# A change to a kernel

A Trainium2 kernel in Tile for eight cores. Each change is traced through the code before it is run; then its result is given, and at the end why.

## The inputs

From the reference program:

~~~python
D_MODEL = 1024
BATCH = 1
SEQ = 512
DEPTH = 2
GRID_W = 64
CTX_LEN = 256
EPS = 1e-6
N_MOD = 6
A_GROUPS = 4
A_GROUP_DIM = 128
A_WIDTH = A_GROUPS * A_GROUP_DIM
CHUNK = 128
N_Q_HEADS = 4
N_KV_HEADS = 2
HEAD_DIM = 128
Q_BLOCK = 128
ROPE_THETA = 10000.0
B_WIDTH = N_Q_HEADS * HEAD_DIM
KV_WIDTH = N_KV_HEADS * HEAD_DIM
AB_IN = 2 * A_WIDTH + B_WIDTH + 2 * KV_WIDTH
AB_OUT = A_WIDTH + B_WIDTH
D_RNN = 1280
RNN_BLOCK = 128
N_RNN_BLOCKS = D_RNN // RNN_BLOCK
CONV_W = 4
RG_C = 8.0
PEER_HEADS = 8
N_KEYS = 128
N_EXPERTS = N_KEYS * N_KEYS
PEER_TOPK = 16
D_KEY = 256
TOKEN_BLOCK = 128
N_EVEN = (DEPTH + 1) // 2
N_ODD = DEPTH // 2
kernel_name = 'hybrid_gmlp_gqa_rglru_peer_trunk'
~~~

The reference program's inputs, by name, type and shape, before any split over the cores:

~~~text
x: bfloat16 [1, 512, 1024]
c: bfloat16 [1, 1024]
ctx: bfloat16 [1, 256, 1024]
c_ctx: bfloat16 [1024]
mod_w: bfloat16 [2, 1024, 6144]
mod_b: bfloat16 [2, 6144]
norm1_g: bfloat16 [2, 1024]
norm2_g: bfloat16 [2, 1024]
ab_w_in: bfloat16 [1, 1024, 2048]
gmlp_norm_g: bfloat16 [1, 512]
gmlp_ws: bfloat16 [1, 4, 128, 128]
gmlp_bs: bfloat16 [1, 4, 128]
q_norm_g: bfloat16 [1, 128]
k_norm_g: bfloat16 [1, 128]
ab_w_out: bfloat16 [1, 1024, 1024]
rg_w_in: bfloat16 [1, 1024, 2560]
rg_conv_w: bfloat16 [1, 4, 1280]
rg_conv_b: bfloat16 [1, 1280]
rg_wa: bfloat16 [1, 2, 10, 128, 128]
rg_ba: bfloat16 [1, 2, 1280]
rg_wx: bfloat16 [1, 2, 10, 128, 128]
rg_bx: bfloat16 [1, 2, 1280]
rg_lambda: bfloat16 [1, 2, 1280]
rg_w_out: bfloat16 [1, 1280, 1024]
peer_wq: bfloat16 [2, 1024, 2048]
peer_keys: bfloat16 [2, 8, 2, 128, 128]
peer_u: bfloat16 [2, 16384, 1024]
peer_v: bfloat16 [2, 16384, 1024]
final_norm_g: bfloat16 [1024]
~~~

## The kernel

This version passes the check below. Parts that the changes do not touch are left out, as marked.

~~~python
import numpy as np
import concourse.bass as bass
from concourse import mybir
from concourse.masks import make_identity
from concourse.kernels.custom_comms import mesh
BF = mybir.dt.bfloat16
HF = mybir.dt.float16
F32 = mybir.dt.float32
I32 = mybir.dt.int32
A = mybir.ActivationFunctionType
O = mybir.AluOpType
X = mybir.AxisListType.X
ET = mybir.EngineType
G8 = [list(range(8))]
# ... lines 15 to 21 stand in the diff
    return {
        "mod_w": (None, None, c8),
        "mod_b": (None, c8),
        "gmlp_norm_g": (None, c4),
        "gmlp_ws": (None, c4, None, None),
        "gmlp_bs": (None, c4, None),
        "peer_u": (None, c8, None),
        "peer_v": (None, c8, None),
    }
def rope_table():
    n = np.arange(512)
    inv = (np.float32(10000.0) ** (-np.arange(32, dtype=np.float32) / np.float32(32))).astype(np.float32)
    ang = np.stack([(n // 64).astype(np.float32)[:, None] * inv, (n % 64).astype(np.float32)[:, None] * inv], 1).reshape(512, 64)
    return np.concatenate([np.cos(ang), np.sin(ang)], 1).astype(np.float32)
class Norm:
    def __init__(self, o, t0, n, Am, Bm, segs, name):
        self.o, self.t0, self.n, self.Am, self.Bm, self.segs = o, t0, n, Am, Bm, segs
        self.sq = o.t([128, 8, n], BF, "sq", tag="sq%d" % (t0 > 0))
        self.xa = o.t([128, 8, n], F32, "xa", tag="xa%d" % (t0 > 0))
        self.h = o.t([128, 8, n], HF, name, tag="hown%d" % (t0 > 0))
    def piece(self, q):
# ... lines 43 to 45 left out
        nc.scalar.activation(self.sq[:, k4, :], xv, A.Square)
        for (a, b, c) in self.segs:
            nc.vector.tensor_tensor(out=self.xa[:, k4, a:b], in0=xv[:, :, a:b], in1=self.Am[:, k4, c:c + 1].broadcast_to((128, 4, b - a)), op=O.mult)
    def end(self):
        o, nc, n = self.o, self.o.nc, self.n
        ps = o.pu([128, n])
        for k in range(8):
            nc.tensor.matmul(ps[:], o.ones[:], self.sq[:, k, :], start=k == 0, stop=k == 7)
        rs = o.t([128, 96], F32, "nr", tag="nr")[:, 0:n]
        nc.scalar.activation(rs, ps[:], A.Sqrt, bias=o.epsT[:], scale=1.0 / 1024)
# ... lines 56 to 60 left out
        for q in range(2):
            k4 = slice(4 * q, 4 * q + 4)
            nc.vector.tensor_tensor(out=self.xa[:, k4, :], in0=self.xa[:, k4, :], in1=r4, op=O.mult)
            for (a, b, c) in self.segs:
                (nc.vector if q else nc.gpsimd).tensor_tensor(out=self.h[:, k4, a:b], in0=self.xa[:, k4, a:b], in1=self.Bm[:, k4, c:c + 1].broadcast_to((128, 4, b - a)), op=O.add)
        return self.h
class FinalNorm:
    def __init__(self, o, t0, g):
        self.o, self.t0, self.g = o, t0, g
        self.sq = o.t([128, 8, 32], BF, "sq", tag="sq%d" % (t0 > 0))
        self.xa = o.t([128, 8, 32], BF, "xa", tag="xa%d" % (t0 > 0))
        self.pT = {}
    def piece(self, q):
# ... lines 74 to 77 left out
        nc.scalar.activation(self.sq[:, k4, :], xv, A.Square)
    def flip(self, q):
        o, nc = self.o, self.o.nc
        self.pT[q] = o.pw([32, 4, 128], BF)
        for k in range(4):
            nc.tensor.transpose(self.pT[q][:, k, :], self.xa[:, 4 * q + k, :], o.ident[:])
    def end(self):
        o, nc = self.o, self.o.nc
        self.flip(0)
        ps = o.pu([32, 1])
        for k in range(8):
            nc.tensor.matmul(ps[:], self.sq[:, k, :], o.ones[:, 0:1], start=k == 0, stop=k == 7)
        self.flip(1)
        rs = o.t([32, 1], F32, "nf", tag="nf")
        nc.scalar.activation(rs[:], ps[:], A.Sqrt, bias=o.epsT[0:32], scale=1.0 / 1024)
        nc.vector.reciprocal(rs[:], rs[:])
        fo = o.t([32, 8, 128], BF, "fo", tag="fo")
        nc.scalar.activation(fo[:, 0:4, :], self.pT[0][:], A.Copy, scale=rs[:])
        nc.vector.tensor_scalar(out=fo[:, 4:8, :], in0=self.pT[1][:], scalar1=rs[:], scalar2=None, op0=O.mult)
        return fo
class K:
    def __init__(self, tc, ins, out):
        self.tc, self.nc, self.ins, self.out = tc, tc.nc, ins, out
    def t(self, shape, dt, name, tag=None, bufs=1):
        return self.sb.tile(shape, dt, name=name, tag=tag or name, bufs=bufs)
    def f(self, shape, dt, name, tag=None, bufs=1):
        return self.ph.tile(shape, dt, name=name, tag=tag or name, bufs=bufs)
    def phase(self, name):
        return self.tc.tile_pool(name=name, bufs=1, reuse_waits="tile")
    def pu(self, shape, dt=F32, name="pu"):
        return self.pp.tile(shape, dt, name=name, tag="pu", bufs=4)
    def pw(self, shape, dt=F32, name="pw"):
        return self.pp.tile(shape, dt, name=name, tag="pw", bufs=2)
    def run(self):
        tc = self.tc
        with tc.tile_pool(name="sb", bufs=1) as sb, tc.tile_pool(name="pp", bufs=1, space=bass.MemoryType.PSUM) as pp:
            self.sb, self.pp = sb, pp
            self.bg = []
            self.after = None
            with self.phase("m0") as self.ph:
                with tc.manual_schedule(engines={ET.SP}):
# ... lines 119 to 123 left out
                with tc.manual_schedule(engines={ET.PE, ET.Activation, ET.DVE}):
                    part = self.bgstart(3)
                    h2 = self.norms[0].end()
# ... lines 127 to 129 left out
                    self.table(A.Gelu_apprx_tanh, self.root)
            with self.phase("p0") as self.ph:
                self.peer(0, 96, [(0, 64, 0), (64, 96, 1)], h2, self.mixer1_weights)
            with self.phase("m1") as self.ph:
                with tc.manual_schedule(engines={ET.PE, ET.Activation, ET.DVE, ET.SP}):
                    self.mixer1()
                    h2 = self.norms[0].end()
                    for i in range(4):
                        self.bgrun(1, "av"[i % 2])
                    self.table(A.Gelu_apprx_tanh, self.root)
            with self.phase("p1") as self.ph:
                self.peer(1, 64, [(0, 64, 0)], h2, lambda T3: None)
    def table(self, func, src=None):
        d = self.t([128, 1], F32, "dum", tag="dum")
        self.nc.scalar.activation(d[:], self.epsT[:] if src is None else src, func, scale=0.0)
    def bgrun(self, n, eng=None):
        for _ in range(min(n, len(self.bg))):
            self.bg.pop(0)()(eng)
    def bgstart(self, n):
        return [self.bg.pop(0)() for _ in range(n)]
    def consts(self):
        nc, ins = self.nc, self.ins
        sp = nc.sync
# ... lines 153 to 155 left out
        cst = self.f([128, 2, 8], BF, "cst")
        sp.dma_start(out=cst[:, 0, :], in_=ins["c"][0].rearrange("(p k) -> p k", p=128))
        sp.dma_start(out=cst[:, 1, :], in_=ins["c_ctx"][:].rearrange("(p k) -> p k", p=128))
        nc.scalar.activation(cT[:].rearrange("p k c -> p c k"), cst[:], A.Silu)
        self.table(A.Sqrt, cT[:, 0, 0:1])
        self.sil = cT
        modw0 = self.load_modw(0, "hall")
        pid = sp.partition_id()
        self.pid = sp.snap(pid)
# ... lines 165 to 171 stand in the diff
        nc.scalar.dma_start(out=sv[16:32, :], in_=ins["norm2_g"][:].rearrange("l (k p) -> (l k) p", p=128))
        nc.scalar.dma_start(out=sv[32:40, :], in_=ins["final_norm_g"][:].rearrange("(k p) -> k p", p=128))
        nc.scalar.dma_start(out=sv[40:52, :], in_=ins["mod_b"][:].rearrange("l (k p) -> (l k) p", p=128))
        nc.scalar.dma_start(out=sv[52:53, :], in_=ins["gmlp_bs"][0])
        srcs = [("x", hf * 256), ("x", hf * 256 + 128), ("c", hf * 128), ("x", 256 - hf * 256), ("x", 384 - hf * 256), ("c", 128 - hf * 128)]
        xs = self.f([128, 6, 1024], BF, "xs")
        self.xs = xs
        for i, (w, off) in enumerate(srcs):
            src = ins["x"] if w == "x" else ins["ctx"]
            sp.dma_start(out=xs[:, i, :], in_=src[0, ds(off, 128), :])
        d = nc.inline_tensor(rope_table(), name="rope")
        trig = self.f([128, 4, 2, 2, 32], F32, "trig")
        gb = self.f([128, 3, 128], BF, "gb")
        self.gb = gb
        ident = self.t([128, 128], BF, "ident")
        make_identity(nc, ident[:])
        self.ident = ident
        identh = self.t([128, 128], HF, "identh")
        nc.vector.tensor_copy(identh[:], ident[:])
        self.identh = identh
        ones = self.t([128, 128], BF, "ones")
        nc.vector.memset(ones[:], 1.0)
        self.ones = ones
        ps = self.pu([128, 53], BF)
        nc.tensor.transpose(ps[:], sv[:], ident[0:53, 0:53])
# ... lines 197 to 200 left out
        w = self.t([128, 8, 640], BF, "w_in0", tag="w_in")
        nc.gpsimd.tensor_copy(w[0:1, 0, 0:640:128], self.mloc[0:1, 0:5, 0])
        cols = [(1024, self.g), (1536, self.kv), (1792, self.kv), (0, self.g), (512, self.g)]
        def tables():
            for j, off in enumerate((hf * 256, 256 - hf * 256)):
                sp.dma_start(out=trig[:, 2 * j:2 * j + 2].rearrange("p i c a f -> p i (c a f)"), in_=d[ds(off, 256), :].rearrange("(i p) c -> p i c", p=128))
            sp.dma_start(out=gb[:, 0, :], in_=ins["q_norm_g"][0:1, :].broadcast_to((128, 128)))
            sp.dma_start(out=gb[:, 1, :], in_=ins["k_norm_g"][0:1, :].broadcast_to((128, 128)))
            sp.dma_start(out=gb[:, 2, :], in_=ins["gmlp_norm_g"][0:1, :].broadcast_to((128, 128)))
        for j, (base, idx) in enumerate(cols):
            if j == 4:
                tables()
            sp.dma_start(out=w[:, :, j * 128:(j + 1) * 128],
                         in_=ins["ab_w_in"][0, :, ds(idx * 128 + base, 128)].rearrange("(k p) n -> p k n", p=128))
        self.w_in0 = w
        wsr = self.f([128, 128], BF, "wsr")
        nc.gpsimd.tensor_copy(wsr[0:1, 0:1], self.mloc[0:1, 0, 0:1])
        sp.dma_start(out=wsr[:], in_=ins["gmlp_ws"][0, 0])
# ... lines 219 to 226 left out
        for slot, (i, q) in enumerate(((0, 0), (0, 1), (1, 0), (1, 1), (2, 1), (3, 1))):
            for c, tab, g in ((0, self.ropeC, g4), (1, self.ropeS, gw)):
                nc.gpsimd.tensor_tensor(out=tab[:, slot], in0=trig[:, i, c].unsqueeze(2).broadcast_to((128, 2, 2, 32)), in1=g[:, q], op=O.mult)
        xo = self.f([96, 1024], BF, "xo", tag="xo")
        nc.gpsimd.tensor_copy(xo[0:96, 0:1], self.mloc[0:96, 0, 0:1])
        for h in range(2):
            sp.dma_start(out=xo[32 * h:32 * h + 32, :], in_=ins["x"][0, ds(self.pid * 32 + 256 * h, 32), :])
            sp.dma_start(out=xo[64 + 16 * h:80 + 16 * h, :], in_=ins["ctx"][0, ds(self.pid * 16 + 128 * h, 16), :])
        self.xo = xo
        self.xT = self.t([128, 8, 96], F32, "xT")
    def late_consts(self):
        nc, ins = self.nc, self.ins
        sp = nc.sync
        wo = self.f([128, 8, 1024], BF, "w_out0")
        nc.gpsimd.tensor_copy(wo[0:1, 0, 0:1], self.modt[0:1, 0, 0:1])
        sp.dma_start(out=wo[:], in_=ins["ab_w_out"][0].rearrange("(k p) n -> p k n", p=128))
        self.w_out0 = wo
        io = np.arange(128, dtype=np.int32)
        iod = nc.inline_tensor(io.reshape(1, 128), name="iota_i")
        self.iotaI = self.t([128, 128], I32, "iotaI")
        sp.dma_start(out=self.iotaI[:], in_=iod[0:1, :].broadcast_to((128, 128)))
        self.iotaF = self.t([128, 128, TC], HF, "iotaF")
        nc.gpsimd.tensor_copy(self.iotaF[:], self.iotaI[:, 0:128].unsqueeze(2).broadcast_to((128, 128, TC)))
# ... lines 250 to 263 stand in the diff
        nc.tensor.transpose(ps[:], self.wsr[:], self.ident[:])
        self.wsT = self.f([128, 128], BF, "wsT")
        nc.scalar.copy(self.wsT[:], ps[:])
    def x_transpose(self):
        nc = self.nc
        ps = self.pu([128, 8, 96], BF)
        for k in range(8):
            nc.tensor.transpose(ps[:, k, :], self.xo[:, k * 128:(k + 1) * 128], self.ident[0:96, 0:96])
        nc.scalar.copy(self.xT[:], ps[:])
    def load_modw(self, l, tag):
        w = self.t([128, 8, 768], BF, "modw", tag=tag)
        self.nc.sync.dma_start(out=w[:], in_=self.ins["mod_w"][l].rearrange("(p k) n -> p k n", p=128))
        return w
    def mod_mm(self, l, mw):
        nc = self.nc
        ps = self.pu([128, 6, 2])
# ... lines 280 to 284 left out
        nc.vector.tensor_tensor(out=ml[:], in0=ps[:], in1=b, op=O.add)
# ... lines 286 to 291 left out
        for a, sc, row in ((a1, 1, 8 * l), (a2, 4, 16 + 8 * l)):
            gn = self.svT[:, row:row + 8].unsqueeze(2).broadcast_to((128, 8, 2))
            nc.vector.scalar_tensor_tensor(out=a[:], in0=m[:, 8 * sc:8 * sc + 8, :], scalar=1.0, in1=gn, op0=O.add, op1=O.mult)
        self.modm[l] = dict(A1=a1[:], B1=m[:, 0:8, :], g1=m[:, 16:24, :], A2=a2[:], B2=m[:, 24:32, :], g2=m[:, 40:48, :])
    def mixer0(self):
        nc = self.nc
        xs, ident, M = self.xs, self.ident, self.modm[0]
        ss = self.f([128, 7], F32, "xss")
        rs = self.f([128, 6], F32, "xrs")
        D = self.f([128, 6, 128], HF, "D", tag="kb")
        junks = self.f([128, 2, 1024], BF, "junks", tag="kn")
        with self.tc.manual_schedule(engines={ET.DVE, ET.Activation}):
            def square(i, c, lo, hi, e):
# ... lines 305 to 307 left out
                else:
                    nc.scalar.activation(junks[:, 0, lo:hi], x, A.Square, accum_out=ss[:, c:c + 1])
            def roots(a, b):
                nc.scalar.activation(rs[:, a:b], ss[:, a:b], A.Sqrt, bias=self.epsT[:], scale=1.0 / 1024)
# ... lines 312 to 324 left out
            nc.vector.tensor_tensor(out=ss[:, 5:6], in0=ss[:, 5:6], in1=ss[:, 6:7], op=O.add)
# ... lines 326 to 328 left out
        for k in range(8):
            if k % 2:
                pl, pc = self.pu([128, 4, 128]), self.pu([128, 2, 128])
            else:
                p = self.pw([128, 6, 128])
                pl, pc = p[:, 0:4, :], p[:, 4:6, :]
            for i, o in enumerate((pl[:, 0, :], pl[:, 1, :], pc[:, 0, :], pl[:, 2, :], pl[:, 3, :], pc[:, 1, :])):
                nc.tensor.matmul(o, xs[:, i, k * 128:(k + 1) * 128], D[:, i, :], start=True, stop=True)
            o = hT[:, k, :].rearrange("p (a b) -> p a b", a=2)
            for c, sl, ps in ((0, slice(0, 256), pl), (1, slice(256, 384), pc)):
                a, bb = M["A1"][:, k, c:c + 1], M["B1"][:, k, c:c + 1]
                ps = ps[:].rearrange("p (a i) t -> p a (i t)", a=2) if k % 2 else ps.rearrange("p (a i) t -> p a (i t)", a=2)
                if (k + c) % 2 == 0:
                    nc.scalar.activation(o[:, :, sl], ps, A.Identity, bias=bb, scale=a)
                else:
                    nc.vector.tensor_scalar(out=o[:, :, sl], in0=ps, scalar1=a, scalar2=bb, op0=O.mult, op1=O.add)
        self.table(A.Gelu_apprx_tanh, hT[:, 7, 256:257])
# ... lines 346 to 353 left out
        def square(src, c):
            junk = self.f([128, 128], BF, "junk", tag="junk")
            nc.scalar.activation(junk[:], src, A.Square, accum_out=st[:, c:c + 1])
        def roots(a, b):
            nc.scalar.activation(st[:, a:b], st[:, a:b], A.Sqrt, bias=self.epsT[:], scale=1.0 / 128)
# ... lines 359 to 374 left out
        for i in range(6):
            own = i < 3
# ... lines 377 to 379 left out
            c0, n = (0, 512) if own else (128, 256)
# ... lines 381 to 412 left out
        ps = heads([1, 3, 5, 0, 2, 4])
# ... lines 414 to 416 left out
        ps = heads([6, 7, 8])
        self.bgrun(1)
        nc.vector.tensor_copy(kT[:, 0:3, :], ps[:])
        send = self.f([128, 8, 2, 48], HF, "send0")
# ... lines 421 to 425 left out
        def softmax(qi):
# ... lines 427 to 439 left out
            P = self.f([128, 768], HF, "P", tag="P", bufs=2) if qi < 2 else self.f([128, 256], HF, "Pc", tag="rt", bufs=4)
            nc.scalar.activation(P[:, 0:nk], S[:, 0:nk], A.Exp, bias=mx[:, 1:2], scale=sc, accum_out=mx[:, 2:3])
            Ps.append((qi, P, nk, mx))
        def divide(qi):
            _, P, nk, mx = Ps[qi]
            nc.vector.reciprocal(mx[:, 3:4], mx[:, 2:3])
            nc.vector.tensor_scalar(out=P[:, 0:nk], in0=P[:, 0:nk], scalar1=mx[:, 3:4], scalar2=None, op0=O.mult)
        def flip(qi):
            _, P, nk, _ = Ps[qi]
# ... lines 449 to 500 left out
        recv = self.f([128, 8, 96], HF, "recv0")
# ... lines 502 to 510 left out
        for half in range(2):
# ... lines 512 to 525 left out
    def resid(self, ps, half, n, gate, segs, t0=0):
# ... lines 527 to 535 left out
    def peer_weights(self, l, parts=("u", "q")):
        nc, ins = self.nc, self.ins
        sp = nc.sync
        if "u" in parts:
# ... lines 540 to 544 left out
            after = {0: 8, 1: 9, 2: 10, 4: 11, 5: 12, 6: 13, 7: 14, 11: 15} if l == 0 else {e: e + 4 for e in range(12)}
# ... lines 546 to 554 left out
            def step(e):
                def go():
                    ur = urs.pop(e)
                    ps = self.pu([128, 8, 128], BF)
                    for k in range(8):
                        tr = nc.tensor.transpose(ps[:, k, :], ur[:, k * 128:(k + 1) * 128], self.ident[:])
                        if self.after is not None:
                            self.tc.add_manual_dep(tr.ins, self.after.ins.name, mybir.DependencyInfo(mybir.DependencyClass.Sync, mybir.DependencyReason.DATA), reason="behind the scans")
# ... lines 563 to 575 left out
        if "q" in parts:
# ... lines 577 to 588 left out
            keysT = self.t([128, 16, 128], BF, "keysT", tag="keysT")
            self.wq, self.keysT = wq, keysT
            def keys(b):
                def go():
                    ps = self.pu([128, 8, 128], BF)
                    for j in range(8):
                        nc.tensor.transpose(ps[:, j, :], kraw[:, 8 * b + j, :], self.ident[:])
                    return lambda eng=None: nc.scalar.copy(keysT[:].rearrange("p c (a b) -> p b c a", a=8)[:, 8 * b:8 * b + 8], ps[:].rearrange("p b (c a) -> p b c a", a=8))
                return go
            self.bg[4:4] = [keys(0), keys(1)]
    def peer(self, l, n, segs, hT, prefetch):
# ... lines 600 to 604 left out
        G = 6 if l == 0 else 4
        sI = [self.f([128, 4, 128], F32, "sI", tag=("o1", "o1", "o2")[i], bufs=2) for i in range(G // 2)]
        qTs, pss = {}, {}
        def query(q4):
            ps = self.pu([128, 4, n])
# ... lines 610 to 613 left out
            qT = self.f([128, 4, n], HF, "qT", tag="qT", bufs=2)
            nc.scalar.copy(qT[:], ps[:])
            qTs[q4] = qT
        def score(q4):
            qT = qTs.pop(q4)
            for i, tok, p in ((q4 % 2, slice(0, 64), 64 * (q4 // 2)), (2, slice(64, n), 32 * q4)):
                if i * 2 >= G:
                    continue
                if i not in pss:
                    pss[i] = self.pw([128, 4, 128])
# ... lines 624 to 628 left out
        with self.tc.manual_schedule(engines={ET.PE, ET.Activation}):
# ... lines 630 to 641 left out
        V = self.t([128, 16, 1024], BF, "V", tag="wq")
# ... lines 643 to 645 left out
        def expert(e):
            for c0 in range(0, 8 * n, W):
                r0 = c0 // n
                ps = self.pu([128, W])
                for k in range(8):
                    nc.tensor.matmul(ps[:], self.UT[:, k, e * 128:(e + 1) * 128], hv[:, r0:r0 + W // n, k, :], start=k == 0, stop=k == 7)
                nc.scalar.activation(Hg[:, e, c0:c0 + W], ps[:], A.Gelu_apprx_tanh)
        hgv = Hg[:].rearrange("p e (r t) -> p e r t", r=8)
        sh = (128, 128, TC)
        hot, grs, T3 = {}, {}, None
        def onehot(i):
            o2 = self.f([128, 128, TC], HF, "o2", tag="o2", bufs=2)
            o1 = self.f([128, 128, TC], HF, "o1", tag="o1", bufs=2)
            bc = lambda j: T3[:, j, i * TC:(i + 1) * TC].unsqueeze(1).broadcast_to(sh)
# ... lines 660 to 663 left out
        def gather(i):
            o1, o2 = hot.pop(i)
            gs = self.f([128, 8, 16, TC], HF, "gs", tag="gs", bufs=2)
            gf = gs[:].rearrange("p s i t -> p t (s i)")
            for tq in range(0, TC, 4):
                ps = self.pu([128, 4, 128])
# ... lines 670 to 672 left out
            gr = self.f([128, 8, 16, TC], HF, "gr", tag="gr", bufs=3)
            mesh.tile_mesh_alltoall_device(self.tc, gr[:].rearrange("p r i t -> p r (i t)"), gs[:].rearrange("p s i t -> p s (i t)"), replica_groups=G8)
            grs[i] = gr
        def gate(lo, hi, groups):
            for e4 in groups:
                for i in range(lo, hi):
                    hx = hgv[:, e4 * 4:e4 * 4 + 4, :, i * TC:(i + 1) * TC]
                    nc.vector.tensor_tensor(out=hx, in0=hx, in1=grs[i][:, :, e4 * 4:e4 * 4 + 4, :].rearrange("p r e t -> p e r t"), op=O.mult)
        nchunk = n // TC
        hc = nchunk // 2
        T = self.topk(n, sI, G)
        ex, tr = (2, 5) if l == 0 else (4, 6)
        at = {7: 0, 9: 1, 11: 2} if l == 0 else {9: 0, 11: 1}
        def stage(e):
            self.bgrun(e > 0)
            expert(e)
            if e >= 5 and e < 9:
                load_v(e - 5)
            if e == 9 and l == 0:
                self.mixer1_vectors()
            if e == ex:
                next(T)
            if e == tr:
                nonlocal T3
                T3 = next(T)
                prefetch(T3)
                onehot(0)
                onehot(1)
            if e == 11 and l == 0:
                self.mixer1_consts()
            if e in at:
                gather(at[e])
                onehot(at[e] + 2)
        hn = n // 2
        def finish(half, q, rcv):
            if half + q < 2:
                ps = self.f([128, 4, hn], F32, "fsum", tag="snd2")
                nc.vector.tensor_reduce(out=ps[:].rearrange("p d t -> p (d t)"), in_=rcv[:].rearrange("p r f -> p f r"), op=O.add, axis=X)
            else:
                ps = self.pu([128, 4, hn])
                for r in range(8):
                    nc.tensor.matmul(ps[:].rearrange("p d t -> p (d t)"), self.identh[:], rcv[:, r, :], start=r == 0, stop=r == 7)
            self.resid(ps, q, hn, M["g2"], [(max(a - half * hn, 0), min(b - half * hn, hn), c) for (a, b, c) in segs if b > half * hn and a < (half + 1) * hn], half * hn)
# ... lines 716 to 724 left out
            self.peer_weights(1, ("u",))
            N1 = self.modm[1]
            norms.extend(self.norm(48 * i, 48, N1["A1"], N1["B1"], hsegs[i], "h1_%d" % i) for i in range(2))
        def done():
            half, q, rcv = pend.pop(0)
            finish(half, q, rcv)
            norms[half].piece(q)
            if half == 0 and q == 1:
                later.append(lambda: self.gather1(0) if l == 0 else self.store(0, later))
        for e in range(12):
            stage(e)
        with self.tc.manual_schedule(engines={ET.PE, ET.DVE, ET.SP}):
            for e in range(12, 16):
                stage(e)
                if e == 13:
                    gate(0, hc, (0, 1, 2))
            self.table(A.Sqrt, Hg[:, 15, 8 * n - 1:8 * n])
            gate(0, hc, (3,))
            self.peer_out(l, hn, V, hgv, pend, norms, late, done, later, gather, onehot, gate, hc, nchunk)
    def peer_out(self, l, hn, V, hgv, pend, norms, late, done, later, gather, onehot, gate, hc, nchunk):
        nc = self.nc
        nxt = gt = hc
        for half in range(2):
            for q in range(2):
                snd = self.f([128, 8, 4, hn], HF, "snd", tag="snd")
                for d in range(4):
                    dt = q * 4 + d
                    ps = self.pu([128, 8 * hn])
                    for e in range(16):
                        nc.tensor.matmul(ps[:], V[:, e, dt * 128:(dt + 1) * 128], hgv[:, e, :, half * hn:(half + 1) * hn], start=e == 0, stop=e == 15)
# ... lines 755 to 759 left out
                    if l == 0 and half == 0 and dt == 3:
                        self.modw1 = self.load_modw(1, "UT")
                    if l == 0 and half == 0 and dt == 6:
                        late()
                    if half == 0 and dt in (0, 2, 3) and nxt < nchunk:
# ... lines 765 to 768 left out
                    if half == 0 and dt in (4, 5, 6) and gt < nchunk:
# ... lines 770 to 775 left out
                    if l == 0 and half == 1 and dt < 2:
                        self.bgrun(1)
                rcv = self.f([128, 8, 4 * hn], HF, "rcv", tag="rcv")
                mesh.tile_mesh_alltoall_device(self.tc, rcv[:], snd[:].rearrange("p s d t -> p s (d t)"), replica_groups=G8)
                pend.append((half, q, rcv))
        if l == 0:
            first = self.early1(0)
            next(first)
            self.bgrun(2)
# ... lines 785 to 789 left out
        if l == 0:
            self.table(A.Gelu_apprx_tanh, self.root)
            for _ in self.early1(1):
                pass
            self.bgrun(4)
    def topk(self, n, sI, G):
        nc = self.nc
        sv = self.f([128, 2 * G, 16], F32, "svk", tag="svk")
        for c in range(2 * G):
            row = sI[c // 4][:, c % 4, :]
            nc.vector.max(sv[:, c, 0:8], row)
            nc.vector.match_replace(out=row, in_to_replace=sv[:, c, 0:8], in_values=row, imm_value=-1e30)
            nc.vector.max(sv[:, c, 8:16], row)
        fl = lambda ap: ap.rearrange("n a b -> n (a b)")
        ii = self.f([128, 2 * G, 16], I32, "ii", tag="ii")
        nc.vector.tensor_scalar(out=fl(ii[:]), in0=fl(sv[:]).bitcast(I32), scalar1=127, scalar2=None, op0=O.bitwise_and)
        fi = self.f([128, G, 2, 16], F32, "fi", tag="fi")
        i4 = ii[:].rearrange("n (h s) a -> n h s a", s=2)
        nc.vector.tensor_scalar(out=fi[:, :, 0, :], in0=i4[:, :, 0, :], scalar1=128.0, scalar2=128.505, op0=O.mult, op1=O.add)
        nc.vector.tensor_copy(fi[:, :, 1, :], i4[:, :, 1, :])
        v4 = sv[:].rearrange("n (h s) a -> n h s a", s=2)
# ... lines 811 to 813 left out
        for (a0, na, nb, off) in ((0, 1, 16, 0), (1, 1, 8, 16), (2, 2, 5, 24), (4, 4, 3, 34), (8, 8, 1, 46)):
            sh = (128, G, na, nb)
            for dst, s4, eng in ((cv, v4, nc.vector), (cp, fi[:], nc.gpsimd)):
                eng.tensor_tensor(out=dst[:, :, off:off + na * nb].rearrange("n h (a b) -> n h a b", a=na),
                                  in0=s4[:, :, 0, a0:a0 + na].unsqueeze(3).broadcast_to(sh),
                                  in1=s4[:, :, 1, 0:nb].unsqueeze(2).broadcast_to(sh), op=O.add)
        m1 = self.f([128, G, 8], F32, "m1", tag="m1")
        m2 = self.f([128, G, 8], F32, "m2", tag="m2")
        cw = self.f([128, G, NC], F32, "cw", tag="cw")
        for h in range(G):
            nc.vector.max(m1[:, h, :], cv[:, h, :])
            nc.vector.match_replace(out=cw[:, h, :], in_to_replace=m1[:, h, :], in_values=cv[:, h, :], imm_value=-1e30)
            nc.vector.max(m2[:, h, :], cw[:, h, :])
        sh = (128, G, NC)
        dd = self.f([128, G, NC], F32, "dd", tag="dd")
        nc.vector.tensor_tensor(out=dd[:], in0=cv[:], in1=m1[:, :, 0:1].broadcast_to(sh), op=O.subtract)
        ee = dd
        yield
        nc.scalar.activation(ee[:], dd[:], A.Exp)
        nc.vector.tensor_tensor(out=cw[:], in0=cv[:], in1=m2[:, :, 7:8].broadcast_to(sh), op=O.is_ge)
        nc.vector.scalar_tensor_tensor(out=fl(ee[:]), in0=fl(ee[:]), scalar=0.99, in1=fl(cp[:]), op0=O.mult, op1=O.add)
        nc.vector.tensor_scalar(out=fl(ee[:]), in0=fl(ee[:]), scalar1=-1.0, scalar2=None, op0=O.add)
        nc.vector.tensor_tensor(out=ee[:], in0=ee[:], in1=cw[:], op=O.mult)
        kk = self.f([128, G, 16], F32, "kk", tag="kk")
        for h in range(G):
            nc.vector.max(kk[:, h, 0:8], ee[:, h, :])
            nc.vector.match_replace(out=ee[:, h, :], in_to_replace=kk[:, h, 0:8], in_values=ee[:, h, :], imm_value=-1.0)
            nc.vector.max(kk[:, h, 8:16], ee[:, h, :])
# ... lines 842 to 846 left out
        nc.vector.scalar_tensor_tensor(out=fl(fr[:]), in0=fl(kk[:]), scalar=0.495, in1=fl(pf[:]), op0=O.add, op1=O.subtract)
        zs = self.f([128, G], F32, "zs", tag="zs")
        nc.vector.tensor_reduce(out=zs[:], in_=fr[:], op=O.add, axis=X)
# ... lines 850 to 856 left out
        nc.vector.tensor_scalar(out=t3[:, 0, :], in0=p1[:, 0, :], scalar1=-1.0, scalar2=None, op0=O.add)
        nc.vector.tensor_copy(t3[:, 1, :], p1[:, 1, :])
        ps = self.pu([128, 3, n], HF)
# ... lines 860 to 867 left out
        T3 = self.f([128, 3, n], HF, "T3", tag="T3")
        nc.vector.tensor_copy(T3[:], ps[:])
        yield T3
    def gather1(self, i):
        h = self.norms[i].end()
        if i == 0:
            self.hall1 = self.t([128, 2, 8, 384], HF, "hall1n", tag="hall")
        hall = self.hall1[:, i]
# ... lines 876 to 892 stand in the diff
        V.tensor_scalar(out=z, in0=e, scalar1=2.0, scalar2=None, op0=O.add)
        V.reciprocal(z, z)
        V.tensor_tensor(out=z, in0=z, in1=e, op=O.mult)
        V.tensor_tensor(out=q, in0=z, in1=z, op=O.mult)
        V.tensor_scalar(out=p, in0=q, scalar1=1.0 / 13, scalar2=None, op0=O.mult)
        for c in (11, 9, 7, 5, 3):
            V.scalar_tensor_tensor(out=p, in0=p, scalar=1.0 / c, in1=q, op0=O.add, op1=O.mult)
# ... lines 900 to 926 stand in the diff
        wr = self.w1[0]
        h = self.h1[half]
        for br, which in ((0, 1), (1, 0)):
            if br not in branches:
                continue
            o = P[:, 512 * br:512 * br + 512].rearrange("p (h r t) -> p h r t", h=2, r=8)
            for k in range(8):
                w = wr[:, k, which, bs]
                if half == 0:
# ... lines 936 to 939 left out
    def early1(self, b):
        P = self.pw([128, 1024])
# ... lines 942 to 944 left out
    def mixer1(self):
        nc, ins, M = self.nc, self.ins, self.modm[1]
        sp = nc.sync
        wr, wg = self.w1
        s2, hc, hb, dg = self.rgc
        self.peer_weights(1, ("q",))
        wo = self.f([128, 10, 1024], BF, "w_out1")
        nc.gpsimd.tensor_copy(wo[0:1, 0, 0:1], self.hall1[0:1, 1, 7, 0:1])
        sp.dma_start(out=wo[:], in_=ins["rg_w_out"][0].rearrange("(k p) n -> p k n", p=128))
        hA, hB = self.h1
        send = self.f([128, 8, 2, 64], HF, "send1")
        xrs, ggs = [], []
        def lat(b):
            P = self.P1[b]
            self.project(P, slice(b * 128, (b + 1) * 128), 1)
            xl = self.f([128, 516], HF, "xl", tag="xl", bufs=2)
            nc.gpsimd.memset(xl[:, 0:2], 0.0)
            nc.gpsimd.memset(xl[:, 514:516], 0.0)
            if b == 0:
                nc.scalar.copy(xl[:, 2:514], P[:, 0:512])
            else:
                nc.vector.tensor_copy(xl[:, 2:514], P[:, 0:512])
            return xl, P
        def gelu(P):
            gg = self.f([128, 512], HF, "gg", tag="gg", bufs=2)
            nc.scalar.activation(gg[:], P[:, 512:1024], A.Gelu_apprx_tanh)
            ggs.append(gg)
        def ctx(b):
            pc = self.pu([128, 256])
            for k in range(8):
                nc.tensor.matmul(pc[:].rearrange("p (h r t) -> p r h t", h=2, r=8), wr[:, k, 1, b * 128:(b + 1) * 128], hB[:, :, k, 16:48].rearrange("p r (h t) -> p r h t", h=2), start=k == 0, stop=k == 7)
            xc = self.f([128, 260], HF, "xc", tag="xc", bufs=2)
            nc.gpsimd.memset(xc[:, 0:2], 0.0)
            nc.gpsimd.memset(xc[:, 258:260], 0.0)
            nc.scalar.copy(xc[:, 2:258], pc[:])
            return xc
        def conv_lat(b, xl):
            ql = self.pu([128, 512])
            for j in range(4):
                nc.tensor.matmul(ql[:], dg[:, 2 * j + b, :], xl[:, j:j + 512], start=j == 0, stop=j == 3)
            xr = self.f([128, 1024], HF, "xr", tag="xr", bufs=2)
            nc.vector.tensor_scalar(out=xr[:, 256:768], in0=ql[:], scalar1=s2[:, 8 + b:9 + b], scalar2=None, op0=O.add)
            xrs.append(xr)
        def conv_ctx(b, xc):
            cb, xr = s2[:, 8 + b:9 + b], xrs[b]
            qc = self.pu([128, 256])
            for j in range(4):
# ... lines 992 to 1041 stand in the diff
        gelu(P)
        conv_lat(0, xl0)
        conv_ctx(0, xc0)
# ... lines 1045 to 1067 stand in the diff
        self.bgrun(6)
        self.after = None
        for half in range(2):
# ... lines 1071 to 1078 stand in the diff
            self.norms[0].piece(half)
    def store(self, i, later=None):
        h = self.norms[i].end()
        if later is None:
            self.store2(i, h)
        else:
            later.append(lambda: self.store2(i, h))
    def store2(self, i, h):
        nc = self.nc
        if i == 0:
            self.fall = self.t([32, 2, 8, 1024], BF, "fall", tag="UT")
# ... lines 1090 to 1094 left out
~~~

## The check

Each version is built for the chip and then run in the instruction-level simulator with its race detector on. The run must end, and the outputs must be finite and agree with the reference within bounds. A version can fail by a data race, a semaphore race, a deadlock, NaN or inf, wrong values, a read of memory that it has not written, or a refusal by the build. The simulator fills memory that was never written with NaN and refuses most reads of bytes that still belong to an earlier tile. Tile gives a tile its slot at its first write; tiles of one tag take their slots in the order in which the code first writes them, while other ready work may be reordered; a deadlock over slots is found when the kernel is built. The race detector takes semaphore waits and drains, with what follows from them, as order. Queue order serves between TensorE's matmuls and transposes, except in the row-tile case below; on another engine it does not order a compute instruction's write after an earlier compute instruction's read, whatever the distance. It also counts as data races, when nothing orders them, two engines on one PSUM bank and 32-partition quadrant, reads included; two matmuls from different row tiles of one tiling mode into one bank and quadrant; and two Pool instructions in which different Q7 cores both read or both write the same 16 partitions, the cores being counted from each operand's start partition. A wait on an engine's compute instruction covers its earlier compute instructions. Most reads of SBUF or PSUM bytes last written under another tensor's name are refused, padding included.

## Change 1, to the kernel above

~~~diff
--- before.py
+++ after.py
@@ -15,7 +15,6 @@
 EPS = 1e-6
 ds = bass.ds
 TC = 16
-SENDERS = [0, 2, 4, 5, 7]
 def input_shard_spec():
     c8 = ("core_a", "core_b", "hbm")
     c4 = ("core_a", "core_b")
@@ -165,7 +164,8 @@
         self.hf = sp.snap(self.pid % 2)
         self.g = nc.s_assert_within(self.pid >> 1, 0, 3, skip_runtime_bounds_check_because="the core index is below 8")
         self.kv = nc.s_assert_within(self.pid >> 2, 0, 1, skip_runtime_bounds_check_because="the core index is below 8")
-        self.bp = nc.s_assert_within((self.pid * 5) >> 3, 0, 4, skip_runtime_bounds_check_because="the core index is below 8")
+        self.own = nc.s_assert_within(self.pid + 0, 0, 7, skip_runtime_bounds_check_because="the core index is below 8")
+        self.quart = sp.snap(self.pid % 4)
         hf = self.hf
         sv = self.t([53, 128], BF, "sv1")
         nc.scalar.dma_start(out=sv[0:16, :], in_=ins["norm1_g"][:].rearrange("l (k p) -> (l k) p", p=128))
@@ -250,14 +250,25 @@
     def mixer1_vectors(self):
         nc, ins = self.nc, self.ins
         sp = nc.sync
-        sv2 = self.sv2 = self.t([22, 128], BF, "sv2")
-        for j in range(4):
-            sp.dma_start(out=sv2[2 * j:2 * j + 2, :], in_=ins["rg_conv_w"][0, j, ds(self.bp * 256, 256)].rearrange("(b p) -> b p", p=128))
-        sp.dma_start(out=sv2[8:10, :], in_=ins["rg_conv_b"][0, ds(self.bp * 256, 256)].rearrange("(b p) -> b p", p=128))
+        blocks = self.blocks = (self.own * 128, self.kv * 128 + 1024)
+        quarter = self.kv * 128 + 1024 + self.quart * 32
+        sv2 = self.sv2 = self.t([19, 128], BF, "sv2")
+        nc.gpsimd.memset(sv2[:], 0.0)
+        row = lambda r, ap: sp.dma_start(out=sv2[r:r + 1, 0:ap.shape[-1]], in_=ap)
+        for b, o in enumerate(blocks):
+            for j in range(4):
+                row(2 * j + b, ins["rg_conv_w"][0, j:j + 1, ds(o, 128)])
+            row(8 + b, ins["rg_conv_b"][0:1, ds(o, 128)])
         for i, nm in enumerate(("rg_ba", "rg_bx", "rg_lambda")):
             for d in range(2):
-                r = 10 + 4 * i + 2 * d
-                sp.dma_start(out=sv2[r:r + 2, :], in_=ins[nm][0, d, ds(self.bp * 256, 256)].rearrange("(b p) -> b p", p=128))
+                row(10 + 3 * i + d, ins[nm][0, d:d + 1, ds(blocks[0], 128)])
+                sp.dma_start(out=sv2[12 + 3 * i:13 + 3 * i, 32 * d:32 * d + 32], in_=ins[nm][0, d:d + 1, ds(quarter, 32)])
+        eye = nc.inline_tensor(np.eye(128, dtype=np.float16), name="eye")
+        self.sel = self.t([128, 32], HF, "sel")
+        sp.dma_start(out=self.sel[:], in_=eye[:, ds(self.quart * 32, 32)])
+        self.place = self.t([64, 128], HF, "place")
+        for d in range(2):
+            sp.dma_start(out=self.place[32 * d:32 * d + 32, :], in_=eye[ds(self.quart * 32, 32), :])
     def ws_transpose(self):
         nc = self.nc
         ps = self.pu([128, 128], BF)
@@ -876,17 +887,16 @@
         mesh.tile_mesh_allgather_device(self.tc, hall, h[:].rearrange("p k t -> p (k t)"), "R p f -> S p R f", replica_groups=G8)
         self.h1 = (self.h1 if i else []) + [hall.rearrange("p r (k t) -> p r k t", k=8)]
     def mixer1_consts(self):
-        nc, ins, bp = self.nc, self.ins, self.bp
-        sp = nc.sync
+        nc = self.nc
         sv = self.sv2
-        ps = self.pu([128, 22], BF)
-        nc.tensor.transpose(ps[:], sv[:], self.ident[0:22, 0:22])
-        s2 = self.t([128, 22], F32, "s2T")
+        ps = self.pu([128, 19], BF)
+        nc.tensor.transpose(ps[:], sv[:], self.ident[0:19, 0:19])
+        s2 = self.t([128, 19], F32, "s2T")
         nc.scalar.copy(s2[:], ps[:])
-        sp4 = self.t([128, 6, 4], F32, "sp4")
+        sp4 = self.t([128, 6, 3], F32, "sp4")
         V = nc.vector
         m, e, z, q, p = (sp4[:, i, :] for i in range(5))
-        lam = s2[:, 18:22]
+        lam = s2[:, 16:19]
         V.tensor_scalar(out=m, in0=lam, scalar1=-1.0, scalar2=None, op0=O.mult)
         V.tensor_tensor(out=p, in0=m, in1=lam, op=O.min)
         nc.scalar.activation(e, p, A.Exp)
@@ -900,27 +910,29 @@
         V.scalar_tensor_tensor(out=p, in0=p, scalar=1.0, in1=z, op0=O.add, op1=O.mult)
         V.tensor_scalar(out=m, in0=m, scalar1=0.0, scalar2=None, op0=O.max)
         V.scalar_tensor_tensor(out=sp4[:, 5, :], in0=p, scalar=2.0, in1=m, op0=O.mult, op1=O.add)
-        hc = self.t([128, 2, 4], F32, "hc")
+        hc = self.t([128, 2, 3], F32, "hc")
         nc.gpsimd.tensor_scalar(out=hc[:, 0, :], in0=sp4[:, 5, :], scalar1=-4.0, scalar2=None, op0=O.mult)
         nc.gpsimd.tensor_scalar(out=hc[:, 1, :], in0=sp4[:, 5, :], scalar1=4.0, scalar2=None, op0=O.mult)
-        hb = self.t([128, 8], F32, "hb")
-        nc.gpsimd.tensor_scalar(out=hb[:], in0=s2[:, 10:18], scalar1=0.5, scalar2=None, op0=O.mult)
+        hb = self.t([128, 6], F32, "hb")
+        nc.gpsimd.tensor_scalar(out=hb[:], in0=s2[:, 10:16], scalar1=0.5, scalar2=None, op0=O.mult)
         dg = self.t([128, 8, 128], BF, "dg", tag="dg")
         for j in range(8):
             nc.gpsimd.tensor_scalar(out=dg[:, j, :], in0=self.ident[:], scalar1=s2[:, j:j + 1], scalar2=None, op0=O.mult)
         self.rgc = s2, hc, hb, dg
     def mixer1_weights(self, T3):
-        nc, ins, bp = self.nc, self.ins, self.bp
+        nc, ins = self.nc, self.ins
         sp = nc.sync
         wr = self.t([128, 8, 2, 256], BF, "w_in1", tag="w_in")
         nc.gpsimd.tensor_copy(wr[0:1, 0, :, 0:1], T3[0:1, 0, 0:2].unsqueeze(2))
-        sp.dma_start(out=wr[:, :, 0, :], in_=ins["rg_w_in"][0, :, ds(bp * 256, 256)].rearrange("(k p) n -> p k n", p=128))
-        sp.dma_start(out=wr[:, :, 1, :], in_=ins["rg_w_in"][0, :, ds(bp * 256 + 1280, 256)].rearrange("(k p) n -> p k n", p=128))
-        wg = self.t([128, 2, 2, 2, 128], BF, "wg", tag="wg")
-        nc.gpsimd.tensor_copy(wg[0:1, :, :, 0, 0:1], T3[0:1, 0, 0:4].rearrange("p (a b c) -> p a b c", a=2, b=2))
+        for b, o in enumerate((self.own * 128, self.kv * 128 + 1024)):
+            for which in (1, 0):
+                sp.dma_start(out=wr[:, :, which, 128 * b:128 * b + 128], in_=ins["rg_w_in"][0, :, ds(o + 1280 * which, 128)].rearrange("(k p) n -> p k n", p=128))
+        wg = self.t([128, 2, 2, 160], BF, "wg", tag="wg")
+        nc.gpsimd.tensor_copy(wg[0:1, :, :, 0:160:128], T3[0:1, 0, 0:8].rearrange("p (a b c) -> p a b c", a=2, b=2))
         for d in range(2):
-            sp.dma_start(out=wg[:, d, 0], in_=ins["rg_wa"][0, d, ds(bp * 2, 2)].rearrange("b i j -> i b j"))
-            sp.dma_start(out=wg[:, d, 1], in_=ins["rg_wx"][0, d, ds(bp * 2, 2)].rearrange("b i j -> i b j"))
+            for i, nm in enumerate(("rg_wa", "rg_wx")):
+                sp.dma_start(out=wg[:, d, i, 0:128], in_=ins[nm][0, d, ds(self.own, 1)].rearrange("b i j -> i (b j)"))
+                sp.dma_start(out=wg[:, d, i, 128:160], in_=ins[nm][0, d, ds(self.kv + 8, 1), :, ds(self.quart * 32, 32)].rearrange("b i j -> i (b j)"))
         self.w1 = wr, wg
     def project(self, P, bs, half, branches=(0, 1)):
         nc = self.nc
@@ -992,50 +1004,63 @@
                 nc.tensor.matmul(qc[:], dg[:, 2 * j + b, :], xc[:, j:j + 256], start=j == 0, stop=j == 3)
             nc.scalar.activation(xr[:, 0:256], qc[:], A.Identity, bias=cb)
             nc.vector.tensor_scalar(out=xr[:, 768:1024], in0=qc[:], scalar1=cb, scalar2=None, op0=O.add)
-        def gates(b, d, mid=lambda: None):
-            u = 2 * d + b
-            xd = xrs[b][:, 256 * d:256 * d + 768]
+        def gates(u, mid=lambda: None):
+            n = 64 if u == 2 else 128
+            x = xrs[u // 2]
+            xd = x[:, 256 * (u % 2):256 * (u % 2) + 768]
+            def both(out, w):
+                for d in range(2):
+                    for c0, c1 in ((0, 512), (512, 768)):
+                        src = x[:, 1024 - c1:1024 - c0][:, ::-1] if d else x[:, c0:c1]
+                        nc.tensor.matmul(out[32 * d:32 * d + 32, c0:c1], w(d), src, start=True, stop=True)
             ts = []
             for w in range(2):
                 pz = self.pw([128, 768])
-                nc.tensor.matmul(pz[:, 0:512], wg[:, d, w, b, :], xd[:, 0:512], start=True, stop=True)
-                nc.tensor.matmul(pz[:, 512:768], wg[:, d, w, b, :], xd[:, 512:768], start=True, stop=True)
-                tt = self.f([128, 768], (F32, HF)[w], "tt%d" % w, tag="tt%d" % w, bufs=4)
-                nc.scalar.activation(tt[:], pz[:], A.Tanh, bias=hb[:, 4 * w + u:4 * w + u + 1], scale=0.5)
+                if u == 2:
+                    both(pz, lambda d: wg[:, d, w, 128:160])
+                else:
+                    nc.tensor.matmul(pz[:, 0:512], wg[:, u, w, 0:128], xd[:, 0:512], start=True, stop=True)
+                    nc.tensor.matmul(pz[:, 512:768], wg[:, u, w, 0:128], xd[:, 512:768], start=True, stop=True)
+                tt = self.f([128, 768], (F32, HF)[w], "tt%d" % w, tag="tt%d" % w, bufs=3)[0:n]
+                nc.scalar.activation(tt, pz[0:n], A.Tanh, bias=hb[0:n, 3 * w + u:3 * w + u + 1], scale=0.5)
                 ts.append(tt)
                 if w == 0:
                     mid()
-            nc.vector.tensor_scalar(out=ts[0][:], in0=ts[0][:], scalar1=hc[:, 1, u:u + 1], scalar2=hc[:, 1, u:u + 1], op0=O.mult, op1=O.add)
-            nc.vector.tensor_scalar(out=ts[1][:], in0=ts[1][:], scalar1=1.0, scalar2=None, op0=O.add)
-            nc.vector.tensor_tensor(out=ts[1][:], in0=ts[1][:], in1=xd, op=O.mult)
+            if u == 2:
+                pz = self.pw([128, 768])
+                both(pz, lambda d: self.sel[:])
+                xd = pz[0:64]
+            nc.vector.tensor_scalar(out=ts[0], in0=ts[0], scalar1=hc[0:n, 1, u:u + 1], scalar2=hc[0:n, 1, u:u + 1], op0=O.mult, op1=O.add)
+            if u == 2:
+                nc.vector.scalar_tensor_tensor(out=ts[1], in0=ts[1], scalar=1.0, in1=xd, op0=O.add, op1=O.mult)
+                return ts
+            nc.vector.tensor_scalar(out=ts[1], in0=ts[1], scalar1=1.0, scalar2=None, op0=O.add)
+            nc.vector.tensor_tensor(out=ts[1], in0=ts[1], in1=xd, op=O.mult)
             return ts
         def decay(units):
             for ts in units:
-                a = self.f([128, 768], F32, "aa", tag="aa", bufs=4)
-                nc.scalar.activation(a[:], ts[0][:], A.Exp, scale=-1.0)
+                a = self.f([128, 768], F32, "aa", tag="aa", bufs=3)[0:ts[0].shape[0]]
+                nc.scalar.activation(a, ts[0], A.Exp, scale=-1.0)
                 ts.append(a)
             for ts in units:
-                nc.scalar.activation(ts[0][:], ts[0][:], A.Tanh, scale=0.5)
-                nc.vector.scalar_tensor_tensor(out=ts[1][:], in0=ts[2][:], scalar=1.0, in1=ts[1][:], op0=O.add, op1=O.mult)
+                nc.scalar.activation(ts[0], ts[0], A.Tanh, scale=0.5)
+                nc.vector.scalar_tensor_tensor(out=ts[1], in0=ts[2], scalar=1.0, in1=ts[1], op0=O.add, op1=O.mult)
             for ts in units:
-                sq = self.f([128, 768], HF, "sqr", tag="sqr", bufs=4)
-                nc.scalar.activation(sq[:], ts[0][:], A.Sqrt, scale=0.25)
+                sq = self.f([128, 768], HF, "sqr", tag="sqr", bufs=3)[0:ts[0].shape[0]]
+                nc.scalar.activation(sq, ts[0], A.Sqrt, scale=0.25)
                 ts.append(sq)
         def drive(ts, eng):
-            eng.tensor_tensor(out=ts[1][:], in0=ts[1][:], in1=ts[3][:], op=O.mult)
-        def scan(d, ts):
-            ux, a, sq = ts[1:]
-            hq = self.f([128, 768], HF, "hq%d" % d, tag="hq%d" % d, bufs=2)
-            if d == 0:
-                ready = nc.vector.tensor_tensor_scan(hq[:], a[:], ux[:], 0.0, O.mult, O.add)
-                return hq[:, 256:768], ready
-            ready = nc.vector.tensor_tensor_scan(hq[:, ::-1], a[:, ::-1], ux[:, ::-1], 0.0, O.mult, O.add)
-            return hq[:, 0:512], ready
-        def total(b, hs):
-            sm = self.f([128, 516], HF, "sm", tag="xl", bufs=2)[:, 0:512]
-            e = nc.vector if b else nc.gpsimd
-            e.tensor_tensor(out=sm, in0=hs[0], in1=hs[1], op=O.add)
-            e.tensor_tensor(out=send[:, :, b, :].rearrange("p r (h t) -> p r h t", h=2), in0=rr(sm), in1=rr(ggs[b][:]), op=O.mult)
+            eng.tensor_tensor(out=ts[1], in0=ts[1], in1=ts[3], op=O.mult)
+        def scan(u, ts):
+            ux, a = ts[1:3]
+            hq = self.f([128, 768], HF, "hq%d" % u)[0:ux.shape[0]]
+            if u == 1:
+                ready = nc.vector.tensor_tensor_scan(hq[:, ::-1], a[:, ::-1], ux[:, ::-1], 0.0, O.mult, O.add)
+                return hq[:, 0:512], ready
+            ready = nc.vector.tensor_tensor_scan(hq, a, ux, 0.0, O.mult, O.add)
+            return hq[:, 256:768], ready
+        def total(b, rec, e):
+            e.tensor_tensor(out=send[:, :, b, :].rearrange("p r (h t) -> p r h t", h=2), in0=rr(rec), in1=rr(ggs[b][:]), op=O.mult)
         rr = lambda ap: ap.rearrange("p (h r t) -> p r h t", h=2, r=8)
         xl0, P = lat(0)
         xc0 = ctx(0)
@@ -1045,23 +1070,24 @@
         xl1, P = lat(1)
         gelu(P)
         xcs = []
-        u00 = gates(0, 0, lambda: xcs.append(ctx(1)))
+        u0 = gates(0, lambda: xcs.append(ctx(1)))
         conv_lat(1, xl1)
-        u01 = gates(0, 1, lambda: conv_ctx(1, xcs[0]))
-        u11 = gates(1, 1)
-        u10 = gates(1, 0)
-        decay([u00, u01, u11])
-        drive(u00, nc.vector)
-        drive(u01, nc.gpsimd)
-        drive(u11, nc.gpsimd)
-        h00, _ = scan(0, u00)
-        h01, _ = scan(1, u01)
-        decay([u10])
-        total(0, (h00, h01))
-        h11, ready = scan(1, u11)
-        drive(u10, nc.vector)
-        h10, _ = scan(0, u10)
-        total(1, (h10, h11))
+        u1 = gates(1, lambda: conv_ctx(1, xcs[0]))
+        u2 = gates(2)
+        decay([u0, u1, u2])
+        drive(u0, nc.vector)
+        drive(u1, nc.gpsimd)
+        h0, _ = scan(0, u0)
+        h1, ready = scan(1, u1)
+        sm = self.f([128, 516], HF, "sm", tag="xl", bufs=2)[:, 0:512]
+        drive(u2, nc.vector)
+        nc.gpsimd.tensor_tensor(out=sm, in0=h0, in1=h1, op=O.add)
+        total(0, sm, nc.gpsimd)
+        h2, _ = scan(2, u2)
+        py = self.pu([128, 512])
+        nc.tensor.matmul(py[:], self.place[0:32, :], h2[0:32], start=True, stop=False)
+        nc.tensor.matmul(py[:], self.place[32:64, :], h2[32:64][:, ::-1], start=False, stop=True)
+        total(1, py[:], nc.vector)
         self.after = ready
         recv = self.f([128, 8, 128], HF, "recv1")
         mesh.tile_mesh_alltoall_device(self.tc, recv[:], send[:].rearrange("p s b t -> p s (b t)"), replica_groups=G8)
@@ -1071,8 +1097,9 @@
             ps = self.pu([128, 4, 64])
             for d in range(4):
                 dt = half * 4 + d
-                for kt in range(10):
-                    nc.tensor.matmul(ps[:, d, :], wo[:, kt, dt * 128:(dt + 1) * 128], recv[:, SENDERS[kt // 2], (kt % 2) * 64:(kt % 2) * 64 + 64], start=kt == 0, stop=kt == 9)
+                for b in range(2):
+                    for r in range(8):
+                        nc.tensor.matmul(ps[:, d, :], wo[:, 8 + r // 4 if b else r, dt * 128:(dt + 1) * 128], recv[:, r, 64 * b:64 * b + 64], start=b + r == 0, stop=b + r == 8)
             self.resid(ps, half, 64, M["g1"], [(0, 64, 0)])
             if half == 0:
                 self.norms = [self.norm(0, 64, M["A2"], M["B2"], [(0, 64, 0)], "h2_1")]
~~~

### Trace

1. The diff, hunk by hunk.
 - Constants: `SENDERS` is removed.
 - `consts`: `self.bp` goes; `self.own` (0 to 7) and `self.quart` (pid % 4) arrive.
 - `mixer1_vectors`: `sv2` shrinks from 22 rows to 19, is zeroed, then filled row by row; new tiles `sel` [128,32] and `place` [64,128], both HF.
 - `mixer1_consts`: columns become 19, `sp4` and `hc` have 3 units, `hb` has 6.
 - `mixer1_weights`: `wr` is loaded from two separate 128-column blocks; `wg` becomes [128,2,2,160].
 - Gates to total: three units instead of four; unit 2 packs two directions on 64 partitions; tags tt, aa and sqr drop to 3 buffers; tags hq0 to hq2 have one each.
 - Main sequence: PSUM tile `py` from tag "pu", two new matmuls, a new order.
 - Output: 16 matmuls per `d`, over `recv[:, r, ...]`.

2. Do the sharded indices cover 1280 channels? Core r owns block r. It shares block 8 + kv, with kv = r >> 2, and takes the 32 channels at `quart * 32`. Core 0: own offset 0, shared 1024, quarter 1024. Core 5: own 640, shared 1152, quarter 1184. Core 7: own 896, shared 1152, quarter 1248, ending at 1280 exactly. Each channel is computed once and nothing leaves the bounds.

3. Do the `sv2` rows agree with their readers? Conv rows are `2 * j + b`, 0 to 7; the bias rows are 8 and 9. For i = 0, 1, 2 the rows are 10,11,12; 13,14,15; 16,17,18. `hb` takes columns 10:16 and is indexed `3 * w + u`, so w = 1, u = 2 reads column 15: rg_bx, quarter. `lam = s2[:, 16:19]` is rg_lambda. In rows 12, 15 and 18 only the first 64 elements are loaded; `nc.gpsimd.memset(sv2[:], 0.0)` supplies the rest, so the transpose reads no unwritten byte. Tile tracks the write-after-write with the DMAs.

4. Weights. `wg[0:1, :, :, 0:160:128]` names columns 0 and 128, shape [1,2,2,2]; T3 gives 8 elements as (a b c) = 2·2·2. The shapes agree. The DMAs then fill 0:128 and 128:160, every byte. `wr` gets 128 columns for each b and which, all four quarters of its 2 × 256. Covered.

5. Unit 2 in `gates`. `both` writes `out[32 * d:32 * d + 32, c0:c1]`, with a stationary operand of 128 rows by 32 columns. The moving operand covers 128 partitions, so the row tile is the full array, and d = 0 and d = 1 differ only in column tile, PSUM quadrants 0 and 1. Could the `start=True` of d = 1 disturb d = 0? The Trainium skill's PSUM page puts the zero region at one bank times the quadrants written, so these are separate. The columns 0:512 and 512:768 are separate banks as well. Reads go to `pz[0:64]` only, which both directions wrote.

6. Direction 1 ordering. For c0, c1 = 0, 512 the source is x[512:1024] reversed, times 1023 down to 512; for 512, 768 it is x[256:512] reversed. So packed column t holds time 1023 − t. The forward scan then yields, in `hq[:, 256:768]`, times 767 down to 256. `h2[32:64][:, ::-1]` restores 256 to 767, the latent span. The values are consistent with the unit-1 route, which returns `hq[:, 0:512]` of x[256:1024].

7. Operand legality on DVE. `scalar_tensor_tensor(out=ts[1], in0=ts[1], scalar=1.0, in1=xd...)` has one PSUM input, the permitted number. `total(1, py[:], nc.vector)` has one as well. The `total` on gpsimd reads SBUF only: `sm` and `ggs[0]`. All starts are partition 0.

8. Slots. The third `pw` tile of unit 2 reuses a slot once the tanh has read it; two slots suffice because tanh for w = 0 frees the first. The aa, sqr and tt tags each receive three tiles in three buffers. No cycle appears.

9. Output accumulation. Start is at `b + r == 0`, only b = 0, r = 0. Stop is at `b + r == 8`, reached only at b = 1, r = 7, the last trip. Middle trip b = 1, r = 3: `8 + r // 4` = 8, `recv[:, 3, 64:128]`. Weight rows 0 to 9 match the blocks. The shared block sums four cores' contributions, each zero outside its quarter, since `place` has identity rows only there. The scheme adds up.

10. The two `py` matmuls:
`nc.tensor.matmul(py[:], self.place[0:32, :], h2[0:32], start=True, stop=False)`
`nc.tensor.matmul(py[:], self.place[32:64, :], h2[32:64][:, ::-1], start=False, stop=True)`
Which array tiles do they occupy? The first contracts 32 rows starting at SBUF partition 0, row tile 0. The second contracts 32 rows starting at partition 32, row tile 32. The skill's tensor-engine page ties the row position to the operands' start partition. Both have 128 stationary columns, so the tiling mode is the same, 32 rows by 128 columns.

11. Where do they write? `py` is `self.pu([128, 512])` in fp32: 2048 bytes, exactly one bank, all four quadrants. Both write every column of it. Does anything order them? Both are TensorE instructions, so Tile leaves them to queue order, which does not serve across row tiles. The dependency through `py` therefore carries no semaphore. `h2` comes from a single scan instruction, so both matmuls wait on the same event and become ready together; no second wait separates them. Nor does any printed instruction sit between them: no drain, no manual dependency. `self.after = ready` comes later and concerns the weight transposes.

12. Could accumulation make it legal, one being start and the other stop? No: the skill's PSUM page says different row tiles may not access the same bank at the same time, that software must synchronise them, and that such pairs into one bank and quadrant were measured raising the collision error. The overlap is a real conflict, not a formality. Finding: an unordered pair on one PSUM bank in all four quadrants.

13. Remaining places. `recv` layout [128, 8, 128] with 64 per block matches `send1` [128,8,2,64]. `sel` and `place` get every byte by DMA before use. The left-out lines might mention `bp`, which the printed text cannot show.

14. Weighing. The indices, shapes, unit packing, time order and accumulation flags hold. The two `py` matmuls form a conflict on every schedule, since neither queue order nor a semaphore separates row tile 0 from row tile 32. No build refusal was found ahead of it. The forecast is a data race reported on the PSUM bank of `py`.

Verdict before the run: it fails with a data race (chance of passing: 5 in 100).

### Result

The version failed with a data race.

~~~text
concourse.bass_interp.WorkerRaceCondition: Worker process crashed during simulation: 1 (exit code 1), 2 (exit code 1), 3 (exit code 1), 4 (exit code 1), 5 (exit code 1), 6 (exit code 1), 7 (exit code 1), 8 (exit code 1)
Worker 1 raised bass_rust.PsumBankConflict: PSUM bank conflict (core 0): PE WRITE(pu_2898) and the earlier PE WRITE(pu_2898) both use PSUM bank 1, partitions 0-31, and nothing orders them: the earlier instruction is PE instruction #3146 and engine PE is only synchronized with PE instructions through #3144. PSUM collision: two Tensor Engine matmuls from different row tiles (stationary operands at SBUF partitions 0 and 32, tiling mode 32x128) write the same PSUM bank quadrant (partitions 0-127 and 0-127) without ordering. The PE array runs different row tiles of one tiling mode concurrently; on  [cut]
Prior Instruction I-2899 :  PE Matmult wait:S[DVE_88]>=307 out=[dt.float32@pu_2898_set:[[512, 128], [1, 512]]] in=[dt.float16@hq2_2896_set+256:[[768, 32], [1, 512]], dt.float16@place_1690_set:[[128, 32], [1, 128]]] start_tensor_calc=True stop_tensor_calc=False tile_size=(32, 128) tile_position=(0, 0) ldweights=False  layer=timed_kernel
Current Instruction I-2900 :  PE Matmult out=[dt.float32@pu_2898_set:[[512, 128], [1, 512]]] in=[dt.float16@hq2_2896_set+25343:[[768, 32], [-1, 512]], dt.float16@place_1690_set+4096:[[128, 32], [1, 128]]] start_tensor_calc=False stop_tensor_calc=True tile_size=(32, 128) tile_position=(32, 0) ldweights=False  update:S[PE_88]+=2 layer=timed_kernel
Prior Instruction Traceback:
File "kernel.py", line 1121, in kernel
K(tc, ins, outs[0]).run()
File "kernel.py", line 134, in run
self.mixer1()
File "kernel.py", line 1088, in mixer1
nc.tensor.matmul(py[:], self.place[0:32, :], h2[0:32], start=True, stop=False)
~~~

## Trying a fix

Steps 10 to 12 found this: I-2899 and I-2900 are the two `py` matmuls, at tile positions (0, 0) and (32, 0), mode 32x128, both writing `pu_2898`, bank 1. Contracting all 64 rows in both, with the other direction's `place` rows zero, puts both on row tile 0.

~~~diff
--- before.py
+++ after.py
@@ -267,7 +267,8 @@
         self.sel = self.t([128, 32], HF, "sel")
         sp.dma_start(out=self.sel[:], in_=eye[:, ds(self.quart * 32, 32)])
-        self.place = self.t([64, 128], HF, "place")
+        self.place = self.t([64, 2, 128], HF, "place")
+        nc.gpsimd.memset(self.place[:], 0.0)
         for d in range(2):
-            sp.dma_start(out=self.place[32 * d:32 * d + 32, :], in_=eye[ds(self.quart * 32, 32), :])
+            sp.dma_start(out=self.place[32 * d:32 * d + 32, d, :], in_=eye[ds(self.quart * 32, 32), :])
     def ws_transpose(self):
         nc = self.nc
@@ -1086,6 +1087,6 @@
         h2, _ = scan(2, u2)
         py = self.pu([128, 512])
-        nc.tensor.matmul(py[:], self.place[0:32, :], h2[0:32], start=True, stop=False)
-        nc.tensor.matmul(py[:], self.place[32:64, :], h2[32:64][:, ::-1], start=False, stop=True)
+        nc.tensor.matmul(py[:], self.place[:, 0, :], h2, start=True, stop=False)
+        nc.tensor.matmul(py[:], self.place[:, 1, :], h2[:, ::-1], start=False, stop=True)
         total(1, py[:], nc.vector)
         self.after = ready
~~~

Both matmuls now start at partition 0 with 64 rows, so queue order serves, and the zero rows add exact zeros because all 64 rows of `h2` are written. `place` grows by 256 bytes per partition, while the change shrank `wg` from 2048 to 1280, which also covers `sel` and the rest of `place`. The memset is ordered before the two DMAs. The remaining risk is a later fault in the output part, which the first run never reached. Chance of passing: 85 in 100.

The patched version passed the check.

The pass confirms that the edits together clear the conflict and that the outputs stay within bounds; the patched version was not run on a chip. It cures the fault, because both matmuls now share one row tile, where queue order serves without a wait. The cost is 256 bytes per partition for `place`. The matmuls in `both` contract 128 partitions, so no other printed place needs mending.

## Why change 1 failed

The deciding rule comes from the PSUM page of the Trainium skill and from the check: queue order does not separate matmuls from different row tiles of one tiling mode that write one bank and quadrant. Before the change no such pair existed here: the gate matmuls contracted 128 partitions, and `total` added the two directions in SBUF.

The fault is real on a chip: the PSUM page measured error 1004 for such pairs at four or more fp32 columns, and here there are 512. This kernel on a chip: not run.

The trace in hindsight. Steps 10 to 12 decided it and hold.

Step 2 is false in "Each channel is computed once": `wr` loads all 128 columns of the shared block on every core, and `ctx(1)` and `conv_lat(1)` process them, so four cores project and convolve each shared block. Only its gates and scans are divided, 32 channels per core.

Step 13's doubt over `bp` rested on left-out lines. The build reached simulation, which settles it: reading a missing `self.bp` would have stopped the kernel's Python before that. The failed run ended before it could confirm the values in steps 6 and 9; the patched version, which keeps that time order and those output matmuls, agreed with the reference within bounds.

To carry over. When a change packs work into partition slices and accumulates it with several matmuls into one PSUM tile, compare the start partitions of the stationary operands. Different row tiles of one tiling mode writing one bank and quadrant, even at disjoint columns, need a semaphore wait or an explicit drain between them, unless they are given one common row tile, as in this repair, or separate banks or quadrants.
